# A change to a kernel

A Trainium2 kernel in Tile. Each change is traced through the code before it is run; then its result is given, and at the end why.

## The inputs

From the reference program:

~~~python
D_MODEL = 2048
BATCH = 1
SEQ = 256
DEPTH = 1
DEC_BATCH = 8
DEC_SEQ = 1
PAST_LEN = 256
PAGE_SIZE = 128
W_A = 2048
N_A_GROUPS = 8
A_GROUP = W_A // N_A_GROUPS
CHUNK = 128
W_B = 2048
N_B_BLOCKS = 16
B_BLOCK = W_B // N_B_BLOCKS
CONV_W = 4
C_RG = 8.0
N_HEADS = 16
HEAD_DIM = 128
N_KV = 4
N_IDX_HEADS = 16
IDX_DIM = 64
TOPK_MAX = 256
QBLOCK = 128
N_BRANCH = 3
EPS = 1e-6
SPLIT_SIZES = (W_A, W_A, W_A, W_B, W_B, N_HEADS * HEAD_DIM, N_KV * HEAD_DIM, N_KV * HEAD_DIM, N_IDX_HEADS * IDX_DIM, IDX_DIM, N_IDX_HEADS, N_HEADS * HEAD_DIM, N_BRANCH * D_MODEL)
N_IN = sum(SPLIT_SIZES)
kernel_name = 'hybrid_gmlp_rglru_dsa_decode_step'
_drawn_inputs = setup_inputs
def setup_inputs(seed: int = 0) -> dict:
    kit = iter(jax.random.split(jax.random.key(seed), 40))
    f32 = jnp.float32
    def nrm(shape, s=1.0):
        return jax.random.normal(next(kit), shape, f32) * s
    n_pages = PAST_LEN // PAGE_SIZE
    n_phys = (DEC_BATCH * n_pages * 5) // 4
    a_c = jax.random.uniform(next(kit), (DEPTH, W_B), f32, 0.9, 0.999)
    p = a_c ** (1.0 / C_RG)
    perm = jax.random.permutation(next(kit), n_phys)
    return {
        'x_prompt': nrm((BATCH, SEQ, D_MODEL)),
        'x_sample': nrm((DEC_BATCH, DEC_SEQ, D_MODEL)),
        'c_prompt': nrm((BATCH, D_MODEL)),
        'c_sample': nrm((DEC_BATCH, D_MODEL)),
        'cache_k': nrm((DEPTH, n_phys, PAGE_SIZE, N_KV, HEAD_DIM)),
        'cache_v': nrm((DEPTH, n_phys, PAGE_SIZE, N_KV, HEAD_DIM)),
        'cache_kidx': nrm((DEPTH, n_phys, PAGE_SIZE, IDX_DIM)),
        'state_conv': nrm((DEPTH, DEC_BATCH, CONV_W - 1, W_B)),
        'state_h': nrm((DEPTH, DEC_BATCH, W_B), 0.5),
        'page_table': perm[:DEC_BATCH * n_pages].reshape(DEC_BATCH, n_pages).astype(jnp.int32),
        'w_mod': nrm((DEPTH, D_MODEL, 3 * D_MODEL), 0.5 * D_MODEL ** -0.5),
        'b_mod': nrm((DEPTH, 3 * D_MODEL), 0.01),
        'g_pre': 1.0 + nrm((DEPTH, D_MODEL), 0.02),
        'w_in': nrm((DEPTH, D_MODEL, N_IN), D_MODEL ** -0.5),
        'g_v': 1.0 + nrm((DEPTH, W_A), 0.02),
        'w_s': nrm((DEPTH, N_A_GROUPS, CHUNK, CHUNK), CHUNK ** -0.5),
        'b_s': nrm((DEPTH, N_A_GROUPS, CHUNK), 0.01),
        'w_conv': nrm((DEPTH, CONV_W, W_B), CONV_W ** -0.5),
        'b_conv': nrm((DEPTH, W_B), 0.01),
        'w_rg_a': nrm((DEPTH, N_B_BLOCKS, B_BLOCK, B_BLOCK), B_BLOCK ** -0.5),
        'b_rg_a': nrm((DEPTH, W_B), 0.01),
        'w_rg_x': nrm((DEPTH, N_B_BLOCKS, B_BLOCK, B_BLOCK), B_BLOCK ** -0.5),
        'b_rg_x': nrm((DEPTH, W_B), 0.01),
        'lam': jnp.log(p) - jnp.log1p(-p),
        'w_pa': nrm((DEPTH, W_A, D_MODEL), W_A ** -0.5),
        'w_pb': nrm((DEPTH, W_B, D_MODEL), W_B ** -0.5),
        'w_pc': nrm((DEPTH, N_HEADS * HEAD_DIM, D_MODEL), (N_HEADS * HEAD_DIM) ** -0.5),
        'w_out': nrm((DEPTH, D_MODEL, D_MODEL), D_MODEL ** -0.5),
        'g_post': 1.0 + nrm((DEPTH, D_MODEL), 0.02),
    }
def setup_inputs(seed=0):
    import zlib
    import numpy as np
    out = dict(_drawn_inputs(seed))
    spreads = {}
    factors = {'g_pre': 2.709,
     'g_v': 7.583,
     'b_s': 8.0,
     'b_rg_a': 37.181,
     'b_rg_x': 26.454,
     'g_post': 23.345,
     'b_conv': 3.097}
    for name, (base, spread) in spreads.items():
        noise = np.random.default_rng([zlib.crc32(name.encode()), seed]).standard_normal(out[name].shape)
        drawn = base * np.exp(spread * noise) if base else spread * noise
        out[name] = jnp.asarray(drawn.astype(out[name].dtype))
    for name, factor in factors.items():
        out[name] = (out[name] * factor).astype(out[name].dtype)
    return out
~~~

## The kernel

This version passes the check below.

~~~python
from collections import defaultdict
from contextlib import ExitStack
import concourse.bass as bass
import concourse.tile as tile
from concourse import mybir
from concourse._compat import with_exitstack
F32 = mybir.dt.float32
F32R = mybir.dt.float32r
I32 = mybir.dt.int32
AF = mybir.ActivationFunctionType
OP = mybir.AluOpType
PSUM = bass.MemoryType.PSUM
P = 128
D = 2048
KB = D // P
NP = 256
NS = 8
T = NP + NS
PAGES = 2
N_PHYS = 20
KEYS = 257
EPS = 1e-6
FILL = -3.0e38
TAKEN = -3.4e38
MASKED = -1.0e30
TOPK = 64
SCALE = 128.0 ** -0.5
U, VA, ZA, XB, ZB, Q, K, V, QI, KI, WI, ZC, GM = (
    0, 2048, 4096, 6144, 8192, 10240, 12288, 12800, 13312, 14336, 14400, 14416, 16464)
ORDER = [("ki", 0)]
ORDER += [("k", j) for j in range(4)] + [("v", j) for j in range(4)] + [("qi", j) for j in range(8)]
ORDER += [("va", j) for j in range(KB)] + [("q", j) for j in range(KB)] + [("zc", j) for j in range(KB)]
ORDER += [x for j in range(KB) for x in (("g2", j), ("pc", j))]
ORDER += [x for j in range(KB) for x in (("u", j), ("za", j))]
ORDER += [x for j in range(KB) for x in (("g0", j), ("pa", j))]
ORDER += [x for j in range(KB) for x in (("xb", j), ("zb", j), ("g1", j - 1)) if x[1] >= 0]
ORDER += [("g1", KB - 1)] + [("pb", j) for j in range(KB)] + [("out", j) for j in range(KB)]
EARLY = 32
PIECES = [(0, 1), (1, 1), (2, 2), (4, 4), (8, 4), (12, 4)]
FOLLOW = [[(0, 0, 1), (8, 0, 1), (16, 0, 1)],
          [(0, 1, 1), (24, 0, 2), (8, 1, 1), (28, 0, 2), (16, 1, 1)]]
FOLLOW += [[(j, k0, nk) for j in range(0, EARLY, 8 // nk)] for k0, nk in PIECES[2:]]
GATES = [(0, 8), (8, 8)]
NRAW = 6
AHEAD = 2
NEAR = 60
CUT = 2
MOD_BY = 22
BATCH = [1, 2, 2, 4, 4, 4, 4, 4]
def _mods():
    out, off = [], 0
    for width in [256 * nk for _, nk in PIECES] + [128 * nk for _, nk in GATES]:
        per = max(1, 1024 // width)
        out.append([])
        for k in range(0, KB, per):
            out[-1].append((width, list(range(k, k + per)), off))
            off += width * per * P
    return out
MODS = _mods()
def _stream():
    items, n = [("m", 0, i) for i in range(len(MODS[0]))], 0
    for q, units in enumerate(FOLLOW):
        ms = [("m", q + 1, i) for i in range(len(MODS[q + 1]))] if q + 1 < len(PIECES) else []
        done = 0
        for x, (j, k0, nk) in enumerate(units):
            while done < len(ms) and (x == 2 if q == 0 else done * MOD_BY * len(units) <= x * EARLY * len(ms)):
                items.append(ms[done])
                done += 1
            items.append(("w", n, [(t, k0, nk) for t in range(j, j + 8 // nk)]))
            n += 1
        assert done == len(ms)
    gate = [("m", q, i) for q in range(len(PIECES), len(MODS)) for i in range(len(MODS[q]))]
    units = 0
    for j in range(EARLY, len(ORDER)):
        for k0 in (0, 8):
            items.append(("w", n, [(j, k0, 8)]))
            n += 1
            if gate and ORDER[j][0] in ("u", "za", "g0", "pa"):
                if units % 16 in (2, 4, 6, 8):
                    items.append(gate.pop(0))
                units += 1
    assert not gate
    return items
STREAM = _stream()
C_GPRE, C_GV, C_GPOST, C_BMOD, C_BCONV, C_WCONV, C_BA, C_BX, C_LAM, C_SH, C_SC, C_END = (
    0, 16, 32, 48, 96, 112, 176, 192, 208, 224, 352, 736)
class Tasks:
    def __init__(self):
        self.at = defaultdict(list)
        self.now = 0
    def spawn(self, gen, delay=1):
        self.at[self.now + delay].append(gen)
    def run(self):
        for gen in self.at.pop(self.now, []):
            d = next(gen, None)
            if d is not None:
                self.at[self.now + d].append(gen)
        self.now += 1
    def drain(self):
        while self.at:
            self.run()
@with_exitstack
def trunk_kernel(ctx: ExitStack, tc: tile.TileContext, a: dict, o: dict):
    nc = tc.nc
    act, dve, pool, pe, sp = nc.scalar, nc.vector, nc.gpsimd, nc.tensor, nc.sync
    const = ctx.enter_context(tc.tile_pool(name="const", bufs=1))
    big = ctx.enter_context(tc.tile_pool(name="big", bufs=6))
    wpool = ctx.enter_context(tc.tile_pool(name="wpool", bufs=1))
    work = ctx.enter_context(tc.tile_pool(name="work", bufs=1))
    ps = ctx.enter_context(tc.tile_pool(name="ps", bufs=1, space=PSUM))
    phase = ExitStack()
    ctx.enter_context(tc.manual_schedule())
    def slot(name, dt=F32, shape=(P, KB, T)):
        return big.tile(list(shape), dt, name=name, tag="big")
    def w(name, n=T, dt=F32):
        return work.tile([P, n], dt, name=name, tag="w", bufs=12)
    def acc(name):
        return ps.tile([P, 512], F32, name=name, tag="acc", bufs=3)
    def pss(name):
        return ps.tile([P, 512], F32, name=name, tag="s", bufs=3)
    def pst(name):
        return ps.tile([P, 512], F32, name=name, tag="t", bufs=2)
    copy = lambda out, x, scale=1.0: act.activation(out, x, AF.Copy, scale=scale)
    mul = lambda out, x, y: dve.tensor_tensor(out, x, y, OP.mult)
    add = lambda out, x, y: dve.tensor_tensor(out, x, y, OP.add)
    sub = lambda out, x, y: dve.tensor_tensor(out, x, y, OP.subtract)
    stt = lambda out, x, s, y, p, q: dve.scalar_tensor_tensor(out, x, s, y, op0=p, op1=q)
    f32 = lambda x: x.bitcast(F32)
    ct = const.tile([P, KB, 9], F32, name="ct")
    sp.dma_start(ct.rearrange("p k r -> p (k r)"), a["cT"])
    par = const.tile([P, C_END], F32, name="par")
    cpad = const.tile([P, KB, 32], F32, name="cpad")
    pool.memset(cpad, 0.0)
    ones = const.tile([P, P], F32, name="ones")
    dve.memset(ones, 1.0)
    warm = pst("warm")
    for _ in range(40):
        pe.matmul(warm[:, 0:P], ones, ones, start=True, stop=True)
    jp = w("jp", P, I32)
    pool.iota(jp, pattern=[[1, P]], base=0, channel_multiplier=-1)
    ident = const.tile([P, P], F32, name="ident")
    dve.tensor_scalar(ident, jp, 0.0, None, op0=OP.is_equal)
    def prm(c, k, n=1):
        return par[:, c + k:c + k + n]
    mA = const.tile([P, KB, 9], F32, name="mA")
    mB = const.tile([P, KB, 9], F32, name="mB")
    mG = const.tile([P, KB, 9], F32, name="mG")
    bsc1 = const.tile([P, KB], F32, name="bsc1")
    hb = const.tile([P, 2 * KB], F32, name="hb")
    sqacc = const.tile([P, T], F32, name="sqacc")
    vsr = const.tile([P, KB, NS], F32, name="vsr")
    rowc = const.tile([P, 16], F32, name="rowc")
    xs = const.tile([P, KB, NS], F32, name="xs")
    st = par[:, C_SC:C_END].rearrange("p (k j b) -> p k j b", k=KB, j=3)
    h0 = par[:, C_SH:C_SC].rearrange("p (k b) -> p k b", k=KB)
    tch = w("tch")
    ctf = ct.rearrange("p k r -> p (k r)")
    act.activation(tch[:, :KB * 9], ctf, AF.Tanh, scale=0.5)
    stt(ctf, tch[:, :KB * 9], 1.0, ctf, OP.add, OP.mult)
    dve.tensor_scalar(cpad[:, :, 0:9], ct, 0.5, None, op0=OP.mult)
    cp = phase.enter_context(tc.tile_pool(name="attn", bufs=1))
    def ctile(name, shape, dt=F32, bufs=1):
        return cp.tile(list(shape), dt, name=name, tag=name, bufs=bufs)
    pti = ctile("pti", [P, 16], I32)
    sli = ctile("sli", [NS, 32], I32)
    pool.iota(sli.rearrange("p (c s h) -> p c s h", c=4, s=2), pattern=[[-2, 4], [-1, 2], [0, 4]], base=0,
              channel_multiplier=1)
    sel = ctile("sel", [NS, 4, 32])
    dve.memset(sel, 0.0)
    dve.tensor_scalar(sel[:, :, 0:8], sli.rearrange("p (c x) -> p c x", c=4), 0.0, None, op0=OP.is_equal)
    rep = ctile("rep", [16, NS, 16])
    dve.tensor_copy(rep, ident[0:16, None, 0:16].to_broadcast([16, NS, 16]))
    blk = ctile("blk", [P, NS])
    dve.memset(blk, 1.0)
    pool.affine_select(blk, blk, [[-16, NS]], OP.is_ge, 0.0, base=0, channel_multiplier=1)
    pool.affine_select(blk, blk, [[16, NS]], OP.is_ge, 0.0, base=15, channel_multiplier=-1)
    qipad = ctile("qipad", [P, 4, 64])
    pool.memset(qipad, 0.0)
    qpad = [ctile(f"qpad{i}", [P, 4, 64]) for i in range(2)]
    ppad = [ctile(f"ppad{i}", [P, PAGES, 4, 64]) for i in range(2)]
    for x in (*qpad, *ppad):
        pool.memset(x, 0.0)
    items = STREAM
    m0 = len(MODS[0])
    RAW = {}
    S = {}
    rawx = slot("rawx", shape=(P, 4, 8 * P))
    free = {"w": [wpool.tile([P, 8 * P], F32, name=f"raw{n}") for n in range(NRAW)],
            "m": [wpool.tile([P, 8 * P], F32, name=f"rawm{n}") for n in range(4)]}
    extra = [rawx[:, n, :] for n in range(4)]
    free["m"] += extra
    lent = max(i for i, it in enumerate(items) if it[0] == "m" and it[1] < len(PIECES))
    ahead = {x: [i for i, it in enumerate(items) if it[0] == x] for x in "wm"}
    resting, units = [], [0]
    def next_load(now):
        while resting and resting[0][0] < now:
            r = resting.pop(0)[1]
            if ahead["m"] and (ahead["m"][0] <= lent or not any(r is x for x in extra)):
                free["m"].append(r)
        if ahead["m"] and ahead["m"][0] > lent:
            free["m"] = [x for x in free["m"] if not any(x is y for y in extra)]
        return min((ahead[x][0] for x in "wm" if ahead[x] and free[x]), default=None)
    def load(i):
        it = items[i]
        ahead[it[0]].pop(0)
        r = RAW[i] = free[it[0]].pop(0)
        if it[0] == "m":
            width, ks, off = MODS[it[1]][it[2]]
            n = width * len(ks)
            sp.dma_start(r[:, :n], bass.AP(tensor=a["wmod"].tensor, offset=off, ap=[[n, P], [1, n]]))
        else:
            sp.dma_start(r, a["wall"][it[1]])
    def used(i):
        r = RAW.pop(i)
        if items[i][0] == "m":
            resting.append((units[0], r))
        else:
            free["w"].append(r)
        return r
    NEAR = 60
    SPLIT = {}
    n_split = [0]
    todo = []
    def split_plan(n=AHEAD):
        if ahead["w"] and ahead["w"][0] <= NEAR:
            n = min(n, 1)
        while len(SPLIT) <= n:
            i = n_split[0]
            if i < len(items) and items[i][0] == "m":
                n_split[0] += 1
                continue
            if i not in RAW:
                return
            n_split[0] += 1
            wh = wpool.tile([P, 8 * P], F32R, name="wh", tag="wh", bufs=AHEAD + 1)
            wl = wpool.tile([P, 8 * P], F32R, name="wl", tag="wl", bufs=AHEAD + 1)
            SPLIT[i] = (wh, wl)
            m = 8 * P // CUT
            todo.extend((i, wh, wl, slice(c, c + m)) for c in range(0, 8 * P, m))
    def split_high(n=0):
        i, wh, _, c = todo[n]
        copy(wh[:, c], RAW[i][:, c])
    def split_low():
        i, wh, wl, c = todo.pop(0)
        sub(wl[:, c], RAW[i][:, c], f32(wh[:, c]))
        if c.stop == 8 * P:
            used(i)
    def split_some(n=None):
        for _ in range(len(todo) if n is None else min(n, len(todo))):
            split_high()
            split_low()
    def rstd(out, x, more=None):
        n = out.shape[1]
        v, t = w("nv")[:, 0:n], w("nt")[:, 0:n]
        dve.tensor_scalar(v, x, 1.0 / D, EPS, op0=OP.mult, op1=OP.add)
        if more is not None:
            stt(v, more, 1.0 / D, v, OP.mult, OP.add)
        act.activation(out, v, AF.Sqrt)
        dve.reciprocal(out, out)
        mul(t, out, out)
        stt(t, t, -0.5, v, OP.mult, OP.mult)
        stt(out, t, 1.5, out, OP.add, OP.mult)
    def rstd_rows(sums):
        p = pss("rsP")
        for c, lo in enumerate((0, P, T - P)):
            for i, x in enumerate(sums):
                pe.matmul(p[:, c:c + 1], x[:, lo:lo + P], ones[:, 0:1], start=i == 0, stop=i == len(sums) - 1,
                          skip_group_check=True)
        r, dg = w("rr")[:, 0:3], w("dg")
        rstd(r, p[:, 0:3])
        dve.tensor_scalar(dg[:, 0:P], ident, r[:, 0:1], None, op0=OP.mult)
        dve.tensor_scalar(dg[:, P:NP], ident, r[:, 1:2], None, op0=OP.mult)
        dve.tensor_scalar(dg[:, NP:T], ident[:, P - NS:P], r[:, 2:3], None, op0=OP.mult)
        yield
        p = pss("rbP")
        pe.matmul(p[:, 0:T], ones, dg, start=True, stop=True)
        yield p[:, 0:T]
    xr = slot("xr")
    for i in range(4):
        sp.dma_start(xr[:, 4 * i:4 * i + 4, :], a["xT"][:, 4 * i:4 * i + 4, :])
    while (i := next_load(0)) is not None:
        load(i)
        if i == 1:
            sp.dma_start(par[:, 0:C_SH], a["par"][:, 0:C_SH])
    sp.dma_start(par[:, C_SH:C_END], a["par"][:, C_SH:C_END])
    sp.dma_start(pti, bass.AP(tensor=a["pt"].tensor, offset=0, ap=[[0, P], [1, 16]]))
    act.activation(w("warm")[:, 0:1], ones[:, 0:1], AF.Sqrt)
    sums = [sqacc, w("sqacc2")]
    for k in range(KB):
        s = w("xsq")
        act.activation(sums[k] if k < 2 else s, xr[:, k, :], AF.Square)
        if k > 1:
            add(sums[k % 2], sums[k % 2], s)
    def norm_x():
        add(sqacc, sums[0], sums[1])
        rows = rstd_rows([sqacc])
        next(rows)
        yield
        S["r"] = next(rows)
        yield
        copy(sqacc, S["r"])
        S["r"] = sqacc
    norm = norm_x()
    pool.tensor_copy(xs, xr[:, :, NP:T])
    dve.tensor_scalar(bsc1, prm(C_BMOD, KB, KB), 1.0, None, op0=OP.add)
    dve.tensor_scalar(hb, prm(C_BA, 0, 2 * KB), 0.5, None, op0=OP.mult)
    hh = slot("hh", F32R)
    hl = slot("hl", F32R)
    part = [slot("part0"), slot("part1")]
    tasks = Tasks()
    MOD = {}
    held = []
    done_h = set()
    def groups_of(q):
        width = MODS[q][0][0]
        groups = min(4, width // P)
        return groups, width // groups
    def mod_products(q, m, r):
        width, ks, _ = MODS[q][m]
        groups, n = groups_of(q)
        if m == 0:
            MOD[q] = pst("pmod")
        for x, k in enumerate(ks):
            for g in range(groups):
                c = x * width + g * n
                pe.matmul(MOD[q][32 * g:32 * g + 32, 0:n], cpad[:, k, :], r[:, c:c + n],
                          start=k == 0, stop=k == KB - 1, skip_group_check=True)
    def mod_item(i):
        _, q, m = items[i]
        held.append(i)
        if len(held) < BATCH[q]:
            return
        for x in held:
            mod_products(q, items[x][2], used(x))
        held.clear()
        if m == len(MODS[q]) - 1:
            if q == 0:
                piece = mod_piece(q)
                next(piece)
                next(norm)
                split_plan(0)
                split_high(0)
                for _ in piece:
                    pass
                for n in range(1, CUT):
                    split_high(n)
                for n in range(CUT):
                    split_low()
                next(norm, None)
            elif q < len(PIECES):
                tasks.spawn(mod_piece(q), 0)
                if q == len(PIECES) - 1:
                    tasks.spawn(gather_kix(), 0)
            else:
                tasks.spawn(mod_gate(q - len(PIECES)), 1)
    def mod_turn(q, ms):
        groups, n = groups_of(q)
        r = 32 * groups
        pt = pss("modT")
        for b in range(n // P):
            pe.transpose(pt[:, b * P:b * P + r], ms[0:r, b * P:(b + 1) * P], ident[0:r, 0:r])
        return pt[:, 0:n].rearrange("p (b g r) -> p b g r", b=n // P, g=4)
    def mod_rows(q):
        groups, n = groups_of(q)
        ms = w("ms")
        copy(ms[0:32 * groups, 0:n], MOD.pop(q)[0:32 * groups, 0:n])
        return ms
    def by_k(x, g):
        return x.rearrange("p (g b) r -> p b g r", g=g)
    def by_k1(x, g):
        b = x.shape[1] // g
        return x.rearrange("p (g b) -> p b g", g=g)[:, :, :, None].to_broadcast([P, b, g, 9])
    def mod_piece(q):
        k0, nk = PIECES[q]
        ms = mod_rows(q)
        yield 1
        pt = mod_turn(q, ms)
        ks = slice(k0, k0 + nk)
        g = groups_of(q)[0] // 2
        add(by_k(mB[:, ks, :], g), pt[:, :, 0:g, 0:9], by_k1(prm(C_BMOD, k0, nk), g))
        add(by_k(mA[:, ks, :], g), pt[:, :, g:2 * g, 0:9], by_k1(bsc1[:, ks], g))
        mul(mA[:, ks, :], mA[:, ks, :], prm(C_GPRE, k0, nk)[:, :, None].to_broadcast([P, nk, 9]))
        r = S["r"]
        ts, samples = {}, w("hsm")[:, 0:nk * NS].rearrange("p (k b) -> p k b", k=nk)
        for k in range(k0, k0 + nk + 1):
            if k < k0 + nk:
                t = ts[k] = w("h_")
                stt(t[:, 0:NP], xr[:, k, 0:NP], mA[:, k, 0:1], r[:, 0:NP], OP.mult, OP.mult)
                act.activation(hh[:, k, 0:NP], t[:, 0:NP], AF.Identity, bias=mB[:, k, 0:1])
                if k == k0:
                    mul(samples, xr[:, ks, NP:T], mA[:, ks, 1:9])
                    mul(samples, samples, r[:, None, NP:T].to_broadcast([P, nk, NS]))
                    add(samples, samples, mB[:, ks, 1:9])
                    copy(hh[:, ks, NP:T], samples)
            if k > k0:
                stt(hl[:, k - 1, 0:NP], ts[k - 1][:, 0:NP], mB[:, k - 1, 0:1], f32(hh[:, k - 1, 0:NP]), OP.add,
                    OP.subtract)
                if k == k0 + 1:
                    sub(hl[:, ks, NP:T], samples, f32(hh[:, ks, NP:T]))
                done_h.add(k - 1)
            yield 1
    def mod_gate(q):
        k0, nk = GATES[q]
        ms = mod_rows(len(PIECES) + q)
        yield 1
        pt = mod_turn(len(PIECES) + q, ms)
        ks = slice(k0, k0 + nk)
        add(by_k(mG[:, ks, :], 4), pt[:, :, :, 0:9], by_k1(prm(C_BMOD, 2 * KB + k0, nk), 4))
        mul(mG[:, ks, :], mG[:, ks, :], prm(C_GPOST, k0, nk)[:, :, None].to_broadcast([P, nk, 9]))
    def gather_kix():
        S["pages"] = nc.values_load_multi_w_load_instructions(
            pti[0:1, :], engines=[mybir.EngineType.SP], min_val=0, max_val=N_PHYS - 1,
            skip_runtime_bounds_check_because="a page table holds pages of the caches")[1]
        kix = S["kix"] = slot("kix", shape=(P, NS, KEYS))
        for i in range(NS * PAGES):
            b, g = divmod(i, PAGES)
            sp.dma_start(kix[:, b, g * P:(g + 1) * P], a["cidx"][bass.ds(S["pages"][i] * P, P), :])
            yield 1
    kT = ctile("kT", [P, 4, T])
    vn = ctile("vn", [P, 2, 512])
    vsb = ctile("vsb", [P, 512])
    wiT = ctile("wiT", [16, T])
    kiT = ctile("kiT", [P, T])
    wn = ctile("wn", [P, 2, 16])
    wsel = ctile("wsel", [P, NS])
    score = ctile("score", [P, 384])
    bias = ctile("bias", [P, 384])
    rs = ctile("rs", [P, 2 * KEYS])
    ss, biasr = rs[0:NS, 0:KEYS], rs[:, KEYS:2 * KEYS]
    vs8 = rs[0:NS, 0:512]
    kih, kil = (ctile(name, [P, NP], F32R) for name in ("kih", "kil"))
    def at(name, n=384, bufs=4):
        return cp.tile([P, n], F32, name=name, tag="at", bufs=bufs)
    def post_ki(j, src):
        copy(wiT, src[0:16])
        copy(kiT[64:P, :], src[64:P])
        sp.dma_start(kiT[0:64, :], kiT[64:P, :])
        act.dma_start(o["ki"], kiT[64:P, :])
        pool.tensor_copy(S["kix"][64:P, :, 256], kiT[64:P, NP:T])
        yield 1
        p = pst("wiP")
        for c in range(2):
            pe.transpose(p[:, c * 16:c * 16 + 16], wiT[:, c * P:(c + 1) * P], ident[0:16, 0:16])
        pe.matmul(p[:, 32:32 + NS], rep.rearrange("p b h -> p (b h)"), wiT[:, NP:T], start=True, stop=True,
                  skip_group_check=True)
        dve.tensor_scalar(wn.rearrange("p c h -> p (c h)"), p[:, 0:32], 1.0 / 32, None, op0=OP.mult)
        stt(wsel, p[:, 32:32 + NS], 1.0 / 32, blk, OP.mult, OP.mult)
        yield 2
        copy(kih, kiT[:, 0:NP])
        sub(kil, kiT[:, 0:NP], f32(kih))
        pool.tensor_copy(S["kix"][0:64, :, 256], kiT[0:64, NP:T])
    def post_k(j, src):
        copy(kT[:, j, :], src)
        if j == 3:
            act.dma_start(o["k"], kT)
        return
        yield
    def post_v(j, src):
        vt = w("vt")
        copy(vt, src)
        act.dma_start(o["v"][j], vt)
        yield 1
        p = pst("vP")
        for c in range(2):
            pe.transpose(p[:, c * P:(c + 1) * P], vt[:, c * P:(c + 1) * P], ident)
        pe.transpose(p[0:NS, 256:384], vt[:, NP:T], ident)
        dve.tensor_copy(vn[:, :, j * P:(j + 1) * P], p[:, 0:256].rearrange("p (c d) -> p c d", c=2))
        dve.tensor_copy(vs8[:, j * P:(j + 1) * P], p[0:NS, 256:384])
        if j == 3:
            yield 2
            p = pst("vsP")
            pe.matmul(p, sel.rearrange("b c r -> b (c r)"), vs8, start=True, stop=True)
            copy(vsb, p)
    def post_qi(j, src):
        qs = src[:, NP:T].rearrange("p (c s) -> p c s", c=4)
        for e in range(2):
            for s in range(2):
                pool.tensor_copy(qipad[64 * e:64 * e + 64, :, 48 * s + 2 * j + e],
                                 qs[64 * e:64 * e + 64, :, s])
        qq = [w("qq", n=NP, dt=F32R) for _ in range(2)]
        for e in range(2):
            h, g = slice(64 * e, 64 * e + 64), slice(64 - 64 * e, P - 64 * e)
            copy(qq[e][h], src[h, 0:NP])
            pool.tensor_tensor(qq[e][g], src[h, 0:NP], f32(qq[e][h]), OP.subtract)
        yield 2
        lg = [pss("lgP") for _ in range(2)]
        for e in range(2):
            for lo, hi in ((0, P), (P, NP)):
                for x in (kih, kil):
                    pe.matmul(lg[e][:, lo:lo + hi], qq[e][:, lo:hi], x[:, 0:hi], start=x is kih, stop=x is kil,
                              skip_group_check=True)
        for e in range(2):
            r = at("relu")
            act.activation(r, lg[e][:, 0:384], AF.Relu)
            hd = 2 * j + e
            for c, (lo, hi) in enumerate(((0, P), (P, 384))):
                if hd == 0:
                    dve.tensor_scalar(score[:, lo:hi], r[:, lo:hi], wn[:, c, 0:1], None, op0=OP.mult)
                else:
                    stt(score[:, lo:hi], r[:, lo:hi], wn[:, c, hd:hd + 1], score[:, lo:hi], OP.mult, OP.add)
        if j == 7:
            tasks.spawn(top_k(), 1)
    def causal(x, fill):
        pool.affine_select(x[:, 0:P], x[:, 0:P], [[-1, P]], OP.is_ge, fill, base=0, channel_multiplier=1)
        pool.affine_select(x[:, P:384], x[:, P:384], [[-1, NP]], OP.is_ge, fill, base=P, channel_multiplier=1)
    def top_k():
        causal(score, FILL)
        p = pss("slP")
        for s in range(2):
            for c in range(4):
                b = 2 * c + s
                pe.matmul(p[32 * c:32 * c + 32, 0:KEYS], qipad[:, c, 32 * s:32 * s + 32], S["kix"][:, b, :],
                          start=s == 0, stop=s == 1, skip_group_check=True)
        sr = at("srelu")
        act.activation(sr[:, 0:KEYS], p[:, 0:KEYS], AF.Relu)
        yield 1
        p = pst("ssP")
        pe.matmul(p[0:NS, 0:KEYS], wsel, sr[:, 0:KEYS], start=True, stop=True)
        copy(ss, p[0:NS, 0:KEYS])
        mx = [ctile(f"mx{i}", [P, 8]) for i in range(3)]
        for r in range(TOPK // 8):
            for i, x in enumerate((score[:, P:384], score[:, 0:P])):
                dve.max(mx[i], x)
                dve.match_replace(x, mx[i], x, TAKEN)
            yield 2
        dve.tensor_scalar(bias, score, -3.35e38, MASKED, op0=OP.is_gt, op1=OP.mult)
        causal(bias, MASKED)
        S["gkv"] = [slot(f"gkv{i}", shape=(P, NS, 2, 2, P)) for i in range(2)]
        tasks.spawn(gather(0), 1)
        yield 1
        for r in range(TOPK // 8):
            dve.max(mx[2][0:NS], ss)
            dve.match_replace(ss, mx[2][0:NS], ss, TAKEN)
            if r % 2:
                yield 1
        yield 2
        dve.tensor_scalar(ss, ss, -3.35e38, MASKED, op0=OP.is_gt, op1=OP.mult)
        yield 1
        p = pst("brP")
        pe.matmul(p[:, 0:KEYS], sel.rearrange("b c r -> b (c r)"), ss, start=True, stop=True)
        copy(biasr, p[:, 0:KEYS])
    def post_va(j, src):
        if j == 0:
            S["vA"] = slot("vA", shape=(P, 2, D))
        g = w("ga")
        act.activation(g, src, AF.Gelu_apprx_tanh)
        s = w("gsq")
        act.activation(s, g, AF.Square)
        if j == 0:
            pool.tensor_copy(sqacc, s)
        else:
            pool.tensor_tensor(sqacc, sqacc, s, OP.add)
        pool.tensor_copy(vsr[:, j, :], g[:, NP:T])
        yield 2
        p = pst("vaP")
        for c in range(2):
            pe.transpose(p[:, c * P:(c + 1) * P], g[:, c * P:(c + 1) * P], ident)
        copy(S["vA"][:, :, j * P:(j + 1) * P], p[:, 0:256].rearrange("p (c d) -> p c d", c=2))
        if j == KB - 1:
            yield 56
            p = pst("vnP")
            for c in range(2):
                pe.matmul(p[:, c:c + 1], sqacc[:, c * P:(c + 1) * P], ones[:, 0:1], start=True, stop=True,
                          skip_group_check=True)
            pe.matmul(p[:, 2:2 + NS], ones, sqacc[:, NP:T], start=True, stop=True, skip_group_check=True)
            r = const.tile([P, 10], F32, name="vrs")
            rstd(r, p[:, 0:10])
            for c in range(2):
                yield 1
                dve.tensor_scalar(S["vA"][:, c, :], S["vA"][:, c, :], r[:, c:c + 1], None, op0=OP.mult)
            yield 1
            mul(vsr, vsr, r[:, None, 2:10].to_broadcast([P, KB, NS]))
            mul(vsr, vsr, prm(C_GV, 0, KB)[:, :, None].to_broadcast([P, KB, NS]))
            sp.dma_start(o["gv"], vsr)
    def post_q(h, src):
        n, hh4 = divmod(h, 4)
        if h == 0:
            S["oc"] = slot("oc")
        qt = w("qt")
        copy(qt, src)
        qs = qt[:, NP:T].rearrange("p (c s) -> p c s", c=4)
        for s in range(2):
            dve.tensor_copy(qpad[n % 2][:, :, 36 * s + hh4], qs[:, :, s])
        if hh4 == 3:
            tasks.spawn(sample(n), 8 if n == 2 else 3)
        yield 1
        p = pss("sP")
        pe.matmul(p[:, 0:P], qt[:, 0:P], kT[:, n, 0:P], start=True, stop=True, skip_group_check=True)
        pe.matmul(p[:, P:384], qt[:, P:NP], kT[:, n, 0:NP], start=True, stop=True, skip_group_check=True)
        yield 1
        e = at("e")
        m = softmax(e, [(p[:, 0:P], bias[:, 0:P], 0, P), (p[:, P:384], bias[:, P:384], P, 384)])
        yield 2
        p = pst("pT")
        for i in range(3):
            pe.transpose(p[:, i * P:(i + 1) * P], e[:, i * P:(i + 1) * P], ident)
        et = at("et")
        copy(et, p[:, 0:384])
        yield 2
        p = pst("oP")
        pe.matmul(p[:, 0:NP], vn[:, 0, n * P:(n + 1) * P], et[:, 0:NP], start=True, stop=False,
                  skip_group_check=True)
        pe.matmul(p[:, P:NP], vn[:, 1, n * P:(n + 1) * P], et[:, NP:384], start=False, stop=True,
                  skip_group_check=True)
        copy(S["oc"][:, h, 0:NP], p[:, 0:NP])
    def softmax(e, parts):
        m = ctile("sm", [P, 8], bufs=4)
        for i, (s, b, lo, hi) in enumerate(parts):
            dve.tensor_tensor_reduce(out=e[:, lo:hi], in0=s, in1=b, op0=OP.add, op1=OP.max, scale=1.0,
                                     scalar=FILL, accum_out=m[:, i:i + 1])
        k = len(parts)
        dve.tensor_scalar(m[:, 2:2 + k], m[:, 0:k], -SCALE, None, op0=OP.mult)
        for i, (s, b, lo, hi) in enumerate(parts):
            act.activation(e[:, lo:hi], e[:, lo:hi], AF.Exp, bias=m[:, 2 + i:3 + i], scale=SCALE,
                           accum_out=m[:, 4 + i:5 + i])
        dve.reciprocal(m[:, 6:6 + k], m[:, 4:4 + k])
        for i, (s, b, lo, hi) in enumerate(parts):
            dve.tensor_scalar(e[:, lo:hi], e[:, lo:hi], m[:, 6 + i:7 + i], None, op0=OP.mult)
    def gather(pair):
        for i in range(NS * PAGES):
            half, page = divmod(i, NS)
            sp.dma_start(S["gkv"][half][:, page].rearrange("p w n x -> p (w n x)"),
                         a["ckv"][pair, bass.ds(S["pages"][i] * P, P), :])
            if i % 2:
                yield 1
    def sample(n):
        gkv = S["gkv"]
        h = n % 2
        yield 1
        p = pss("ssP")
        for s in range(2):
            for c in range(4):
                b = 2 * c + s
                pe.matmul(p[32 * c:32 * c + 32, 0:NP], qpad[n % 2][:, c, 32 * s:32 * s + 32],
                          gkv[b // 4][:, PAGES * (b % 4):PAGES * (b % 4) + PAGES, 0, h, :], start=s == 0, stop=s == 1,
                          skip_group_check=True)
        for s in range(2):
            for c in range(4):
                b = NP + 2 * c + s
                pe.matmul(p[32 * c:32 * c + 32, NP:KEYS], qpad[n % 2][:, c, 32 * s:32 * s + 32],
                          kT[:, n, b:b + 1], start=False, stop=s == 1, skip_group_check=True)
        yield 1
        e = at("se")
        softmax(e, [(p[:, 0:KEYS], biasr, 0, KEYS)])
        yield 1
        p = pst("spT")
        for i in range(2):
            pe.transpose(p[:, i * P:(i + 1) * P], e[:, i * P:(i + 1) * P], ident)
        pv = p[:, 0:256].rearrange("p (g c x) -> p g c x", g=2, c=4)
        for s in range(2):
            dve.tensor_copy(ppad[n % 2][:, :, :, 36 * s:36 * s + 4], pv[:, :, :, 4 * s:4 * s + 4])
        yield 1
        p = pst("soP")
        first = True
        for s in range(2):
            for g in range(PAGES):
                for c in range(4):
                    pe.matmul(p[32 * c:32 * c + 32, 0:P], ppad[n % 2][:, g, c, 32 * s:32 * s + 32],
                              gkv[c // 2][:, (2 * c + s) % 4 * PAGES + g, 1, h, :], start=first, stop=s == 1 and g == 1,
                              skip_group_check=True)
                first = False
        if n == 1:
            tasks.spawn(gather(1), 1)
        so = at("so")
        stt(so[:, 0:P], vsb[:, n * P:(n + 1) * P], e[:, 256:257], p[:, 0:P], OP.mult, OP.add)
        yield 1
        p = pst("soT")
        pe.transpose(p[:, 0:P], so[:, 0:P], ident)
        for h in range(4):
            dve.tensor_copy(S["oc"][:, 4 * n + h, NP:T].rearrange("p (c s) -> p c s", c=4),
                            p[:, 0:P].rearrange("p (c s h) -> p c s h", c=4, s=8)[:, :, 0:2, h])
    def hi_lo(j, x, scale=1.0, pair=None):
        ah, al = pair or (S["ah"], S["al"])
        copy(ah[:, j, :], x, scale)
        if scale == 1.0:
            sub(al[:, j, :], x, f32(ah[:, j, :]))
        else:
            stt(al[:, j, :], x, scale, f32(ah[:, j, :]), OP.mult, OP.subtract)
    def operands(j):
        if j == 0:
            S["ah"] = slot("ah", F32R)
            S["al"] = slot("al", F32R)
    def silu2(src):
        t = w("tz")
        act.activation(t, src, AF.Tanh, scale=0.5)
        d = w("dz")
        stt(d, t, 1.0, src, OP.add, OP.mult)
        return d
    def post_zc(j, src):
        d = silu2(src)
        if j < 8:
            yield 8 - j
        operands(j)
        x = w("xc_")
        stt(x, S["oc"][:, j, :], 0.5, d, OP.mult, OP.mult)
        hi_lo(j, x)
    G = {}
    def post_g(j, src):
        t = G[j] = w("tg")
        act.activation(t, src, AF.Tanh, scale=0.5)
        return
        yield
    def post_pc(j, src):
        if j == 0:
            S["mg"] = slot("mg")
        stt(S["mg"][:, j, :], G.pop(j), 1.0, src, OP.add, OP.mult)
        return
        yield
    def post_pa(j, src):
        x = w("gp")
        stt(x, G.pop(j), 1.0, src, OP.add, OP.mult)
        pool.tensor_tensor(S["mg"][:, j, :], S["mg"][:, j, :], x, OP.add)
        return
        yield
    def post_g1(j, src):
        act.activation(S["tg"][:, j, :], src, AF.Tanh, scale=0.5)
        return
        yield
    def post_pb(j, src):
        if j == 0:
            S["mh"] = slot("mh", F32R)
            S["ml"] = slot("ml", F32R)
        x = w("gp")
        stt(x, S["tg"][:, j, :], 1.0, src, OP.add, OP.mult)
        add(x, x, S["mg"][:, j, :])
        hi_lo(j, x, 0.5, (S["mh"], S["ml"]))
        return
        yield
    def post_u(j, src):
        operands(j)
        g = j // 2
        gu = w("gu")
        act.activation(gu, src, AF.Gelu_apprx_tanh)
        p = pss("spP")
        for c in range(2):
            pe.matmul(p[:, c * P:(c + 1) * P], S["vA"][:, c, j * P:(j + 1) * P], S["wsT"][:, g, :], start=True,
                      stop=True, skip_group_check=True)
        yield 1
        x = w("sp")
        stt(x[:, 0:NP].rearrange("p (c i) -> p c i", c=2), p[:, 0:NP].rearrange("p (c i) -> p c i", c=2),
            prm(C_GV, j), S["bsb"][:, None, g, :].to_broadcast([P, 2, P]), OP.mult, OP.add)
        dve.tensor_scalar(x[:, NP:T], vsr[:, j, :], rowc[:, g:g + 1], rowc[:, 8 + g:9 + g], op0=OP.mult, op1=OP.add)
        mul(x, x, gu)
        G[j] = x
    def post_za(j, src):
        d = silu2(src)
        x = G.pop(j)
        stt(x, x, 0.5, d, OP.mult, OP.mult)
        hi_lo(j, x)
        return
        yield
    def post_xb(j, src):
        operands(j)
        xp = S["xp"][j % 3]
        copy(xp[:, 3:3 + T], src)
        xc = w("xc")
        taps = [prm(C_WCONV, i * KB + j) for i in range(4)]
        act.activation(xc[:, 0:NP], src[:, 0:NP], AF.Identity, bias=prm(C_BCONV, j), scale=taps[3])
        for i in range(3):
            stt(xc[:, 0:NP], xp[:, i:i + NP], taps[i], xc[:, 0:NP], OP.mult, OP.add)
        stt(xc[:, NP:T], src[:, NP:T], taps[3], S["cs"][:, j, :], OP.mult, OP.add)
        pool.tensor_copy(S["convo"][:, j, 0:3], xp[:, NP:NP + 3])
        pool.tensor_copy(S["convo"][:, j, 19:27], xp[:, 3 + NP:3 + T])
        yield 1
        wgh, wgl, xch, xcl = S["gate"]
        copy(wgh, S["wrg"][:, :, j, :])
        pool.tensor_tensor(wgl, S["wrg"][:, :, j, :], f32(wgh), OP.subtract)
        copy(xch, xc)
        pool.tensor_tensor(xcl, xc, f32(xch), OP.subtract)
        yield 1
        p = [pss("gaP"), pss("giP")]
        for i in range(2):
            for n, (x, y) in enumerate(((wgh, xch), (wgh, xcl), (wgl, xch))):
                pe.matmul(p[i][:, 0:T], x[:, i, :], y, start=n == 0, stop=n == 2)
        yield 1
        tr, ti = w("tr"), w("ti")
        act.activation(tr, p[0][:, 0:T], AF.Tanh, bias=hb[:, j:j + 1], scale=0.5)
        act.activation(ti, p[1][:, 0:T], AF.Tanh, bias=hb[:, KB + j:KB + j + 1], scale=0.5)
        dve.tensor_scalar(tr, tr, 1.0, S["cl"][:, j:j + 1], op0=OP.add, op1=OP.mult)
        aa, th = w("aa"), w("th")
        act.activation(aa, tr, AF.Exp)
        act.activation(th, tr, AF.Tanh, scale=-1.0)
        stt(ti, ti, 1.0, xc, OP.add, OP.mult)
        a2 = w("a2")
        pool.tensor_tensor(a2, aa, aa, OP.mult)
        stt(th, a2, 1.0, th, OP.add, OP.mult)
        yield 1
        act.activation(th, th, AF.Sqrt, scale=0.25)
        mul(ti, ti, th)
        h = w("h")
        dve.tensor_tensor_scan(h[:, 0:NP], aa[:, 0:NP], ti[:, 0:NP], 0.0, OP.mult, OP.add)
        mul(h[:, NP:T], aa[:, NP:T], h0[:, j, :])
        add(h[:, NP:T], h[:, NP:T], ti[:, NP:T])
        pool.tensor_copy(S["hout"][:, j, :], h[:, NP - 1:T])
        yield 1
        x = w("hx")
        stt(x, h, 0.5, G.pop(j), OP.mult, OP.mult)
        hi_lo(j, x)
        if j == KB - 1:
            sp.dma_start(o["conv"], S["convo"])
            sp.dma_start(o["h"], S["hout"])
    def post_zb(j, src):
        G[j] = silu2(src)
        return
        yield
    def post_out(j, src):
        if j == 0:
            S["o"] = slot("o")
            S["x"] = slot("x", shape=(P, 2, D))
            sp.dma_start(S["x"], a["xp"].rearrange("(c p) d -> p c d", c=2))
            act.activation(w("warm")[:, 0:1], ones[:, 0:1], AF.Sqrt)
        s = sqacc if j == 0 else w("osq")
        act.activation(s, src, AF.Square)
        if 0 < j < KB - 1:
            pool.tensor_tensor(sqacc, sqacc, s, OP.add)
        S["osq"] = s
        dve.tensor_scalar(S["o"][:, j, 0:NP], src[:, 0:NP], mG[:, j, 0:1], None, op0=OP.mult)
        mul(S["o"][:, j, NP:T], src[:, NP:T], mG[:, j, 1:9])
        return
        yield
    POST = dict(ki=post_ki, k=post_k, v=post_v, qi=post_qi, va=post_va, q=post_q, zc=post_zc, g2=post_g, pc=post_pc,
                u=post_u, za=post_za, g0=post_g, pa=post_pa, xb=post_xb, zb=post_zb, g1=post_g1, pb=post_pb,
                out=post_out)
    def start_a():
        phase.close()
        ab = phase.enter_context(tc.tile_pool(name="branches", bufs=1))
        S["wsT"] = ab.tile([P, 8, P], F32, name="wsT")
        S["bsb"] = ab.tile([P, 8, P], F32, name="bsb")
        sp.dma_start(S["wsT"], a["wsT"])
        sp.dma_start(S["bsb"].rearrange("p g i -> p (g i)"),
                     bass.AP(tensor=a["bs"].tensor, offset=0, ap=[[0, P], [1, 1024]]))
        sp.dma_start(rowc, bass.AP(tensor=a["bs"].tensor, offset=1024, ap=[[0, P], [1, 16]]))
        pool.affine_select(S["wsT"], S["wsT"], [[0, 8], [1, P]], OP.is_ge, 0.0, base=0, channel_multiplier=-1)
        S["tg"] = ab.tile([P, KB, T], F32, name="tg")
        S["xp"] = [ab.tile([P, 3 + T], F32, name=f"xp{i}") for i in range(3)]
        for x in S["xp"]:
            pool.memset(x[:, 0:3], 0.0)
        S["gate"] = [ab.tile([P, 2, P], F32R, name=f"wg{i}") for i in range(2)]
        S["gate"] += [ab.tile([P, T], F32R, name=f"xcs{i}") for i in range(2)]
        S["convo"] = ab.tile([P, KB, 27], F32, name="convo")
        S["hout"] = ab.tile([P, KB, 9], F32, name="hout")
        S["cl"] = ab.tile([P, KB], F32, name="cl")
        log_sigmoid(ab, S["cl"], prm(C_LAM, 0, KB))
        pool.tensor_copy(S["convo"][:, :, 3:19].rearrange("p k (j b) -> p k j b", j=2), st[:, :, 1:3, :])
        cs = S["cs"] = ab.tile([P, KB, NS], F32, name="cs")
        ct_ = ab.tile([P, KB, NS], F32, name="ct_")
        for i in range(3):
            x = ct_ if i else cs
            taps = prm(C_WCONV, i * KB, KB)[:, :, None].to_broadcast([P, KB, NS])
            pool.tensor_tensor(x, st[:, :, i, :], taps, OP.mult)
            y = x if i else prm(C_BCONV, 0, KB)[:, :, None].to_broadcast([P, KB, NS])
            pool.tensor_tensor(cs, cs, y, OP.add)
    def log_sigmoid(ab, out, x):
        t = [ab.tile([P, KB], F32, name=f"ls{i}") for i in range(4)]
        dve.tensor_scalar(t[0], x, -1.0, None, op0=OP.mult)
        dve.tensor_tensor(t[0], t[0], x, OP.min)
        act.activation(t[0], t[0], AF.Exp)
        dve.tensor_scalar(t[1], t[0], 2.0, None, op0=OP.add)
        dve.reciprocal(t[1], t[1])
        mul(t[0], t[0], t[1])
        mul(t[1], t[0], t[0])
        last = 19
        dve.tensor_scalar(t[2], t[1], 1.0 / last, 1.0 / (last - 2), op0=OP.mult, op1=OP.add)
        for d in range(last - 4, 0, -2):
            mul(t[2], t[2], t[1])
            dve.tensor_scalar(t[2], t[2], 1.0 / d, None, op0=OP.add)
        mul(t[2], t[2], t[0])
        dve.tensor_scalar(t[3], x, 0.0, 4.0, op0=OP.min, op1=OP.mult)
        stt(out, t[2], -8.0, t[3], OP.mult, OP.add)
    def start_b():
        S["wrg"] = slot("wrg", shape=(P, 2, KB, P))
        sp.dma_start(S["wrg"], a["wrg"])
    BEFORE = {("pc", 8): start_a, ("pa", 2): start_b}
    RHS = dict(pc="a", pa="a", pb="a", out="m")
    ACC = {}
    def product(j, k0, nk, wh, wl):
        kind, f = ORDER[j]
        if k0 == 0 and (kind, f) in BEFORE:
            BEFORE[kind, f]()
        early = j < EARLY
        last = k0 + nk == KB
        if early or k0 == 0:
            ACC[j] = pss("acc") if early and not last and j % 4 == 3 else acc("acc")
        c = ACC[j]
        xh, xl = {None: (hh, hl), "a": (S.get("ah"), S.get("al")), "m": (S.get("mh"), S.get("ml"))}[RHS.get(kind)]
        assert RHS.get(kind) or done_h.issuperset(range(k0, k0 + nk))
        for kk in range(nk):
            k = k0 + kk
            for n, (x, y) in enumerate(((wh, xh), (wh, xl), (wl, xh))):
                pe.matmul(c[:, 0:T], x[:, kk * P:(kk + 1) * P], y[:, k, :],
                          start=n == 0 and (kk == 0 if early else k == 0),
                          stop=n == 2 and (kk == nk - 1 if early else k == KB - 1))
        if early:
            pj = part[j // KB][:, j % KB, :]
            if k0 == 0:
                (copy if j % 2 else dve.tensor_copy)(pj, c[:, 0:T])
            elif not last:
                add(pj, c[:, 0:T], pj)
            else:
                x = w("sum")
                add(x, c[:, 0:T], pj)
                tasks.spawn(POST[kind](f, x), 1)
        elif last:
            tasks.spawn(POST[kind](f, c[:, 0:T]), 1)
        tasks.run()
    for i, it in enumerate(items):
        while (x := next_load(units[0])) is not None:
            load(x)
        if i == 1:
            next(norm)
        late = it[0] == 'w' and ORDER[it[2][0][0]][0] == "zb"
        pieces = len(it[2]) if it[0] == "w" else 0
        if i >= m0 and not late:
            split_plan()
            split_some(CUT // 2 if pieces > 2 else None)
        if it[0] == "m":
            mod_item(i)
            continue
        units[0] += 1
        wh, wl = SPLIT.pop(i)
        col = 0
        for j, k0, nk in it[2]:
            product(j, k0, nk, wh[:, col:col + nk * P], wl[:, col:col + nk * P])
            col += nk * P
            if col == 4 * P:
                split_some()
        if late:
            split_plan(AHEAD - 1)
            split_some()
    tasks.drain()
    banks = {}
    def turn(c, g):
        p = banks[c, g] = (acc if len(banks) < 3 else pss if len(banks) < 5 else pst)("oT")
        for i in range(4):
            pe.transpose(p[:, i * P:(i + 1) * P], S["o"][:, 4 * g + i, c * P:(c + 1) * P], ident)
    def sums_of(p, x):
        for c in range(2):
            pe.matmul(p[:, c:c + 1], x[:, c * P:(c + 1) * P], ones[:, 0:1], start=True, stop=True,
                      skip_group_check=True)
        pe.matmul(p[:, 2:10], ones, x[:, NP:T], start=True, stop=True, skip_group_check=True)
    p = pss("rsP")
    r = w("rr")[:, 0:10]
    turn(0, 0)
    sums_of(p, sqacc)
    sums_of(p[:, 16:26], S["osq"])
    rstd(r, p[:, 0:10], p[:, 16:26])
    order = [(0, 0), (0, 1), (1, 1), (1, 0), (0, 2), (1, 2), (0, 3), (1, 3)]
    for c, g in order[1:]:
        turn(c, g)
    yt = slot("yt", shape=(P, 2, 512))
    for c, g in order:
        if (c, g) == (0, 3):
            x = S["o"][:, :, NP:T]
            mul(x, x, r[:, None, 2:10].to_broadcast([P, KB, NS]))
            add(xs, x, xs)
            sp.dma_start(o["ys"], xs)
        y = S["x"][:, c, g * 512:(g + 1) * 512]
        if (c, g) in ((1, 0), (1, 2)):
            t = yt[:, g // 2, :]
            act.activation(t, banks[c, g], AF.Copy, scale=r[:, c:c + 1])
            pool.tensor_tensor(y, y, t, OP.add)
        else:
            stt(y, banks[c, g], r[:, c:c + 1], y, OP.mult, OP.add)
        sp.dma_start(o["yp"][c * P:(c + 1) * P, g * 512:(g + 1) * 512], y)
    phase.close()
def _layout(i):
    import numpy as np
    cols = dict(u=U, va=VA, za=ZA, xb=XB, zb=ZB, q=Q, k=K, v=V, qi=QI, zc=ZC, g0=GM, g1=GM + D, g2=GM + 2 * D)
    mats = dict(pa="w_pa", pb="w_pb", pc="w_pc", out="w_out")
    w_in = i["w_in"][0]
    wall = np.zeros((sum(x[0] == "w" for x in STREAM), P, 8, P), np.float32)
    tiles = {}
    for n, (kind, j) in enumerate(ORDER):
        if kind == "ki":
            t = np.zeros((KB, P, P), np.float32)
            v = w_in.reshape(KB, P, -1)
            t[:, :, 0:16] = v[:, :, WI:WI + 16]
            t[:, :, 64:P] = v[:, :, KI:KI + 64]
        else:
            m, c = (i[mats[kind]][0], j * P) if kind in mats else (w_in, cols[kind] + j * P)
            t = m[:, c:c + P].reshape(KB, P, P)
        tiles[n] = t
    for kind, n, blocks in STREAM:
        if kind == "w":
            at = 0
            for j, k0, nk in blocks:
                wall[n, :, at:at + nk] = tiles[j][k0:k0 + nk].transpose(1, 0, 2)
                at += nk
    wm = i["w_mod"][0].reshape(KB, P, 3, D)
    cols_of = [np.concatenate([wm[:, :, t, k0 * P:(k0 + nk) * P] for t in (0, 1)], 2) for k0, nk in PIECES]
    cols_of += [wm[:, :, 2, k0 * P:(k0 + nk) * P] for k0, nk in GATES]
    wmod = np.concatenate([np.concatenate([v[k] for k in ks], 1).reshape(-1)
                           for v, loads in zip(cols_of, MODS) for _, ks, _ in loads])[None]
    def feat(x):
        return np.moveaxis(x.reshape(x.shape[:-1] + (KB, P)), -1, 0)
    x = np.concatenate([i["x_prompt"][0], i["x_sample"][:, 0]], 0)
    c = np.concatenate([i["c_prompt"], i["c_sample"]], 0)
    par = np.concatenate([feat(v).reshape(P, -1) for v in (
        i["g_pre"][0], i["g_v"][0], i["g_post"][0], i["b_mod"][0].reshape(3, D), i["b_conv"][0], i["w_conv"][0],
        i["b_rg_a"][0], i["b_rg_x"][0], i["lam"][0])] + [
        feat(i["state_h"][0]).transpose(0, 2, 1).reshape(P, -1),
        feat(i["state_conv"][0]).transpose(0, 3, 2, 1).reshape(P, -1)], 1)
    ins = dict(
        wall=wall.reshape(-1, P, 8 * P), wmod=wmod, par=par,
        xp=i["x_prompt"][0], xT=feat(x).transpose(0, 2, 1), cT=feat(c).transpose(0, 2, 1).reshape(P, -1),
        pt=i["page_table"].reshape(1, -1),
        ckv=np.stack([i["cache_k"][0].transpose(0, 3, 2, 1), i["cache_v"][0]], 2).reshape(
            -1, P, 2, 2, 2 * P).transpose(3, 0, 1, 2, 4).reshape(2, -1, 4 * P),
        cidx=np.concatenate([i["cache_kidx"][0].transpose(0, 2, 1)] * 2, 1).reshape(-1, P),
        wsT=i["w_s"][0].transpose(2, 0, 1),
        bs=np.concatenate([i["b_s"][0].reshape(-1), i["w_s"][0, :, 0, 0], i["b_s"][0, :, 0]])[None],
        wrg=np.stack([i["w_rg_a"][0], i["w_rg_x"][0]]).transpose(2, 0, 1, 3))
    return {k: np.ascontiguousarray(v) for k, v in ins.items()}
OUTS = dict(yp=(NP, D), ys=(P, KB, NS), k=(P, 4, T), v=(4, P, T), ki=(64, T), conv=(P, KB, 27), h=(P, KB, 9), gv=(P, KB, NS))
def _build(nc, ins):
    a = {n: nc.dram_tensor(f"in_{n}", v.shape, mybir.dt.from_np(v.dtype), kind="ExternalInput").ap()
         for n, v in ins.items()}
    o = {n: nc.dram_tensor(f"out_{n}", s, F32, kind="ExternalOutput").ap() for n, s in OUTS.items()}
    with tile.TileContext(nc) as tc:
        trunk_kernel(tc, a, o)
def _results(r):
    import numpy as np
    yp, ys, k, v, ki, conv, h, gv = (np.asarray(r[f"out_{n}"]) for n in OUTS)
    def rows(x):
        return np.ascontiguousarray(x.transpose(2, 1, 0).reshape(x.shape[2], -1))
    kt = k.transpose(2, 1, 0)
    vt = v.transpose(2, 0, 1)
    kit = ki.T
    cv = conv.transpose(2, 1, 0).reshape(27, D)
    hr = rows(h)
    c = np.ascontiguousarray
    return (c(yp[None]), c(rows(ys)[:, None]), c(kt[None, None, :NP]), c(vt[None, None, :NP]), c(kit[None, None, :NP]),
            c(cv[None, None, 0:3]), c(hr[None, 0:1]), c(kt[None, NP:, None]), c(vt[None, NP:, None]),
            c(kit[None, NP:, None]), c(cv[3:].reshape(1, 3, NS, D).transpose(0, 2, 1, 3)), c(hr[None, 1:]),
            c(rows(gv)[None, :, None]))
def kernel(**inputs):
    import numpy as np
    import concourse.bacc as bacc
    from concourse.bass_utils import run_bass_kernel_spmd
    ins = _layout({n: np.asarray(v) for n, v in inputs.items()})
    nc = bacc.Bacc("TRN2", target_bir_lowering=False, num_devices=1, dynamic_dma_scratch_size=1024)
    _build(nc, ins)
    r = run_bass_kernel_spmd(nc, [{f"in_{n}": v for n, v in ins.items()}], core_ids=[0])
    return _results(r.results[0])
~~~

## The check

Each version is built for the chip and then run in the instruction-level simulator with its race detector on. The run must end, and the outputs must be finite and agree with the reference within bounds. A version can fail by a data race, a semaphore race, a deadlock, NaN or inf, wrong values, a read of memory that it has not written, or a refusal by the build. The simulator fills memory that was never written with NaN and refuses most reads of bytes that still belong to an earlier tile. Tile gives a tile its slot at its first write; tiles of one tag take their slots in the order in which the code first writes them, while other ready work may be reordered; a deadlock over slots is found when the kernel is built.

## Change 1, to the kernel above

~~~diff
--- before.py
+++ after.py
@@ -482,11 +482,11 @@
             h, g = slice(64 * e, 64 * e + 64), slice(64 - 64 * e, P - 64 * e)
             copy(qq[e][h], src[h, 0:NP])
             pool.tensor_tensor(qq[e][g], src[h, 0:NP], f32(qq[e][h]), OP.subtract)
-        yield 2
+        yield 3
         lg = [pss("lgP") for _ in range(2)]
         for e in range(2):
-            for lo, hi in ((0, P), (P, NP)):
-                for x in (kih, kil):
+            for x in (kih, kil):
+                for lo, hi in ((P, NP), (0, P)):
                     pe.matmul(lg[e][:, lo:lo + hi], qq[e][:, lo:hi], x[:, 0:hi], start=x is kih, stop=x is kil,
                               skip_group_check=True)
         for e in range(2):
~~~

### Trace

1. Hunk one: in `post_qi`, `yield 2` becomes `yield 3`. The tag "w" tiles `qq` live one task tick longer, and `top_k` with everything it spawns moves one tick later. Hunk two: the loops over `x` and the `(lo, hi)` ranges are swapped and the ranges reversed. It touches the two `lgP` banks (tag "s"), columns 128:384 and 0:128.

2. Loop order in one bank, e=0. Before: kih on 0:128 (start), kil on 0:128, kih on 128:384 (start), kil on 128:384. After: kih on 128:384 (start), kih on 0:128 (start), kil on 128:384, kil on 0:128.
 Does the second start harm the first range? The Trainium skill's PSUM page says a start matmul clears the written bits of the whole 2 KiB bank over the quadrants it writes. Bits for 128:384 are therefore clear when kil arrives there without start, so it overwrites. The kih product is lost for queries 128..255, and their scores come from the tiny residual `kil` alone. `skip_group_check=True` silences the group check. The top-64 choice in the second chunk becomes nearly arbitrary: finite but wrong. Columns 0:128 stay right.

3. Do the longer-lived `qq` tiles exhaust the 12 "w" slots? Per tick in the qi stretch: `sum` plus two `qq`, 3 tiles. From the first `qq` to its read three ticks later come the other `qq`, 3, 3 and one `sum`, about 8 tiles. At the va border it is `sum`, `ga`, `gsq`, again 3. The resumed task was listed before the newer post in that tick. Below 12, so no slot cycle here.

4. Tick arithmetic. Let the last product of qi7 (ORDER index 16) run at tick n. `spawn` with delay 1 puts `post_qi(7)` at n+1. Its second part was at n+3 and is now at n+4. `top_k` starts at n+5 (was n+4). Round r=0 is at n+6, r=7 at n+20, and bias is written at n+22 (was n+21).

5. When does the first softmax read bias? Indices 17..31 take n+1..n+15. Index 32 (va15) is past EARLY and calls `product` twice, n+16 and n+17. q0 takes n+18 and n+19. `post_q(0)` runs at n+20, scores at n+21, softmax at n+22. That is the same tick as bias. `top_k` was appended to that tick during n+20, `post_q` during n+21, so `top_k` runs first. The bias write precedes its read; this closes on `self.at[self.now + d].append(gen)`.

6. `gather(0)` is spawned from n+22 and starts at n+23 (was n+22). It has 16 loads with a yield after each odd i, so 8 steps: i=0,1 at n+23; i=6,7 at n+26; i=14,15 at n+30 (was n+29). The last two write `gkv[1]` pages 6 and 7.

7. When does `sample(0)` read them? q3's last product is at n+25, `post_q(3)` at n+26, and `tasks.spawn(sample(n), 8 if n == 2 else 3)` puts it at n+29. After `yield 1` its matmuls are at n+30. Within n+30, who goes first? In the list for n+29, sample was appended during n+26 and gather during n+28. Sample therefore runs first at n+29 and re-enters n+30 first. At n+30 sample issues its matmuls before gather issues i=14,15.
 For s=1, c=3, b=7 the operand is `gkv[1][:, 6:8, 0, 0, :]`. Nothing has written those pages under this tile; the slot belongs to the six-deep "big" ring, where earlier tiles lay. Before the change gather ended at n+29, one tick earlier.

8. Could something else order it? Dependencies follow the traced program order, so the later DMA is made to wait for the read (write after read), not the reverse. `mod_item` does not call `tasks.run`, so it shifts no tick. The order is fixed on every schedule.

9. `biasr`: the ss rounds run n+23..n+26, then n+27, n+29, and the copy is at n+30. Sample's softmax is at n+31. Closed.

10. Weighing. Two faults are certain: lost kih products (wrong values, visible only in compared outputs) and sample's read of two pages of `gkv[1]` before their loads are issued. The read is refused when met, before any output comparison. The forecast is a read of bytes never written for this tile, with wrong values as second choice.

Verdict before the run: it reads memory that it has not written, or goes out of bounds (chance of passing: 2 in 100).

### Result

The version read memory that it had not written, or went out of bounds.

~~~text
RuntimeError: Attempt to read data for sbuf tensor gkv1_3997 (id: 363) accessed memory that's potentially conflicting with
  - part1_250 (line 114, id: 63)
~~~

## Trying a fix

Step 7 found this: tensor `gkv1_3997` is read by `sample(0)` before the final loads of `gather(0)`, while those bytes still belong to `part1_250`. The repair must restore the gather's tick. Step 2's lost `kih` product is mended too, with one `start` per `lgP` bank.

~~~diff
--- before.py
+++ after.py
@@ -488,5 +488,5 @@
             for x in (kih, kil):
                 for lo, hi in ((P, NP), (0, P)):
-                    pe.matmul(lg[e][:, lo:lo + hi], qq[e][:, lo:hi], x[:, 0:hi], start=x is kih, stop=x is kil,
+                    pe.matmul(lg[e][:, lo:lo + hi], qq[e][:, lo:hi], x[:, 0:hi], start=x is kih and lo == P, stop=x is kil,
                               skip_group_check=True)
         for e in range(2):
@@ -523,5 +523,5 @@
                 dve.max(mx[i], x)
                 dve.match_replace(x, mx[i], x, TAKEN)
-            yield 2
+            yield 2 if r < TOPK // 8 - 1 else 1
         dve.tensor_scalar(bias, score, -3.35e38, MASKED, op0=OP.is_gt, op1=OP.mult)
         causal(bias, MASKED)
~~~

The last `top_k` round stays at n+20, but `bias` returns to n+21 and `gather(0)` to n+22 through n+29, ahead of the sample matmuls at n+30. Everything spawned afterwards regains its former tick. In each `lgP` bank the only `start` clears all bits, the second `kih` range overwrites, and both `kil` products add. The remaining risk is the longer `qq` life; about eight live "w" tiles fit twelve slots, and the "s" tiles are consumed within their tick. Chance of passing: 91 in 100.

The patched version passed the check.

The pass confirms that `gather(0)` again comes ahead of the read by `sample(0)`; the patched version was not run on a chip. The patch cures that fault without reversing either hunk, but gives up the later tick for `bias` and all that follows it. The `start` edit makes each bank's accumulation right by the code, yet no run tested it alone, so its need is not proven by a run. Restoring the gather's tick was one repair, not the only possible one: by the code, spawning `sample(0)` one tick later would also put its read behind the last loads, though that was not run. Not every "s" tile is consumed within its tick: `lgP` is, but `sP` in `post_q` is read one tick after its matmuls, as in the kernel before the change.

## Why change 1 failed

The deciding rule is in the code: `run` takes a tick's tasks in the order in which they were appended, and dependencies follow that program order, so a load issued after a read of its bytes can only wait for the read. Before the change the gather ended at n+29, one tick ahead of the read. The message names no pages; by the tick count, pages 6 and 7 of `gkv[1]` are the only ones whose loads come after the read.

A chip would be harmed too: the matmul would consume stale `part1` values as keys.

The second rule, from the Trainium skill's PSUM page, is that a start clears the written bits of the whole bank over its quadrants. The old loop order finished both products of one range before the next start.

The trace in hindsight. Step 7 decided it, with step 6's count of n+30 for the last two loads. The result settles the read of another tile's bytes. Step 2's fault rests on the Trainium skill's PSUM page and was not run to a comparison by itself. The patched version does not have it: `start=x is kih and lo == P` starts only the first matmul of each bank, and the `kih` matmul on 0:128 then overwrites on clear bits.

To carry over. When a yield in a hand-scheduled task chain changes, recount the ticks of every task it spawns against fixed-tick readers, including list order within a shared tick. When matmuls of several column ranges in one PSUM bank are reordered, check that no start in the same quadrants falls between another range's first matmul and its last accumulating one.
